# A change to a kernel

A Trainium2 kernel in raw Bass. Each change is traced through the code before it is run; then its result is given, and at the end why.

## The inputs

From the reference program:

~~~python
D_MODEL = 1024
BATCH = 1
SEQ = 512
DEPTH = 2
N_MEM = 256
BLOCK_Q = 128
MIX_WIDTH = D_MODEL
MEM_WIDTH = D_MODEL // 4
MAIN_WIDTH = MIX_WIDTH - MEM_WIDTH
MEM_HEADS = 4
MEM_DIM = MEM_WIDTH // MEM_HEADS
MLA_V = 64
MLA_HEADS = MAIN_WIDTH // MLA_V
MLA_NOPE = 64
MLA_ROPE = 32
MLA_QK = MLA_NOPE + MLA_ROPE
Q_LORA = 384
KV_LORA = 256
ROPE_THETA = 10000.0
MAX_POS_OFFSET = 4096
FOX_DIM = 64
FOX_HEADS = MAIN_WIDTH // FOX_DIM
EPS = 1e-6
N_A = (DEPTH + 1) // 2
N_B = DEPTH // 2
A_IN = Q_LORA + KV_LORA + MLA_ROPE + MEM_WIDTH + MIX_WIDTH
B_IN = 3 * MAIN_WIDTH + FOX_HEADS + MEM_WIDTH + MIX_WIDTH
DEPTH_2 = 1
CHUNK = 64
SSD_HEADS = 16
SSD_HEAD_DIM = 64
SSD_INNER = SSD_HEADS * SSD_HEAD_DIM
SSD_GROUPS = 2
SSD_STATE = 128
SSD_CONV = 4
SSD_SCAN_CHUNK = CHUNK
CONV_DIM = SSD_INNER + 2 * SSD_GROUPS * SSD_STATE
SB_HEADS = 16
SB_HEAD_DIM = 64
SB_INNER = SB_HEADS * SB_HEAD_DIM
SB_BLOCK = 128
N_BRANCH = 2
IN_COLS = sum(IN_SIZES)
_drawn_inputs = setup_inputs
def setup_inputs(seed=0):
    out = dict(first_inputs(seed))
    for name, value in second_inputs(seed + 1).items():
        if name != "x":
            out[name + "_2"] = value
    return out
def setup_inputs(seed=0):
    import zlib
    import numpy as np
    out = dict(_drawn_inputs(seed))
    spreads = {}
    factors = {'norm_post': 4.422,
     'mem_norm': 7.424,
     'q_norm_a': 6.038,
     'kv_norm_a': 3.917,
     'b_gate_2': 46.847,
     'conv_b_2': 17.932,
     'd_skip_2': 139.691,
     'norm_pre_2': 4.692,
     'dt_bias_2': 2.819,
     'a_log_2': 3.979,
     'ssd_norm_2': 23.935,
     'norm_post_2': 7.132}
    for name, (base, spread) in spreads.items():
        noise = np.random.default_rng([zlib.crc32(name.encode()), seed]).standard_normal(out[name].shape)
        drawn = base * np.exp(spread * noise) if base else spread * noise
        out[name] = __import__('jax').numpy.asarray(drawn.astype(out[name].dtype))
    for name, factor in factors.items():
        out[name] = (out[name] * factor).astype(out[name].dtype)
    return out
~~~

## The kernel

This version passes the check below. Parts that the changes do not touch are left out, as marked.

~~~python
from contextlib import ExitStack
import numpy as np
import concourse.bass as bass
from concourse import mybir
P = 128
F32 = mybir.dt.float32
I32 = mybir.dt.int32
BF16 = mybir.dt.bfloat16
F32R = mybir.dt.float32r
ALU = mybir.AluOpType
ACT = mybir.ActivationFunctionType
AX = mybir.AxisListType
ds = bass.ds
D = 1024
T = 512
MB = T // P
# ... lines 17 to 19 left out
MEM_W, MAIN_W = D // 4, D - D // 4
HD = 64
MEM_H, A_H, B_H = MEM_W // HD, MAIN_W // HD, MAIN_W // HD
# ... lines 23 to 29 left out
C_H, C_G, C_N, TAPS = 16, 2, 128, 4
# ... lines 31 to 41 left out
        self.sem, self.total = sem, 0
# ... lines 43 to 48 left out
        self.sem, self.base = sem, base
# ... lines 50 to 59 left out
        self.before = before
# ... lines 61 to 70 left out
        self.evac = evac
# ... lines 72 to 98 left out
        self.add = add
# ... lines 100 to 134 left out
class Sweep:
# ... lines 136 to 149 left out
    def item(self, n):
        p, b = self.steps[n // 2]
        X = self.pairs[p]
# ... lines 153 to 162 left out
def build(nc, i, out):
    ctx = ExitStack()
    with ctx:
        def sb(name, shape, dt=F32):
# ... lines 167 to 169 left out
        bank = [ctx.enter_context(nc.psum_tensor(f"bank{n}", [P, 512], F32)) for n in range(8)]
# ... lines 171 to 176 left out
        junk = sb("junk", [P, D])
        row = sb("row", [P, D])
        ident, tri_le, tri_gt, ones = (sb(n, [P, P]) for n in ("ident", "tri_le", "tri_gt", "ones"))
# ... lines 180 to 183 left out
        small = sb("small", [P, 64])
        eps_t = sb("eps_t", [P, 1])
        one_t = sb("one_t", [P, 1])
# ... lines 187 to 200 left out
        def cut(at, *shape):
            assert at + int(np.prod(shape)) <= ARENA, (at, shape)
            return view(arena, at, *shape)
# ... lines 204 to 223 left out
        lat = cut(L0 + 2560 + 4608, MB, LAT)
        memkT, memv = cut(ARENA - 1024, MEMB, N_MEM), cut(ARENA - 512, MEMB, MEM_W)
# ... lines 226 to 236 stand in the diff
        x_in = [cut(11264 + n * 516, 516) for n in range(2)]
        acc = [cut(11264 + 1032 + n * 512, T) for n in range(2)]
        xcT = cut(0, CONVC, T)
# ... lines 240 to 246 left out
        c_dt, c_u, dtA, acs, tot, eacs, etot, eend = (cut(23552 + n * 64, MB, C_H) for n in range(8))
        segD = [cut(24064 + n * 512, MB, P) for n in range(2)]
        att = [cut(25088 + n * 512, MB, P) for n in range(2)]
        off = cut(26112, T)
        a_neg = sb("a_neg", [P, C_H])
# ... lines 252 to 255 left out
        b_gate = cut(L0, 2 * D)
        g_tmp = [cut(L0 + 2048 + n * 512, T) for n in range(4)]
# ... lines 258 to 264 stand in the diff
        params_first = count("params_first")
        params = count("params")
# ... lines 267 to 274 left out
        C = {n: count(n) for n in (
# ... lines 276 to 284 left out
        def project(w, c0, width, n, groups, product, dst, func=ACT.Copy, loop=False, evac=True, first=0):
            rows = w.shape[0] // P
            kp = min(rows, PIECE // width)
            of_chunk = [(r, min(kp, rows - r)) for r in range(0, rows, kp)]
            of_chunk = of_chunk[first:] + of_chunk[:first]
            piece0, before = len(pieces), products[0]
            for c in range(n):
                pieces.extend((width, r) for _, r in of_chunk)
            products[0] += n * groups * len(of_chunk)
            parity = 1 - last_bank[0] if evac else 0
            banks_free = C["evac"].total - last_bank[1] if evac else C["evac"].total
            last_bank[:] = [(parity + n - 1) % 2, groups if evac else 0]
            return Projection(n=n, groups=groups, width=width, pieces=of_chunk, piece0=piece0, before=before,
                              src=None, product=product, dst=dst, func=func, loop=loop, w=w, c0=c0, parity=parity,
                              banks_free=banks_free, evac=C["evac"].take(n * groups) if evac else None)
# ... lines 300 to 309 left out
        def bank_of(S, s, g):
            return bank[4 * ((S.parity + s) % 2) + g]
        def tokens_by(k0=0):
            def product(x, w, kk, g):
# ... lines 314 to 320 stand in the diff
            return place
        def project_sp(sp, S):
            def emit(k, s):
                for j, (r0, r) in enumerate(S.pieces):
                    q = s * len(S.pieces) + j
                    p = S.piece0 + q
                    if p >= RAW or not isinstance(k, int) or k:
                        sp.wait_ge(w_rest.sem, p - RAW + 1 + S.turn * k)
                    src = S.w.rearrange("(k p) n -> p k n", p=P)[:, r0:r0 + r, ds(S.c0 + (2 * k + s) * S.width, S.width)]
                    sp.dma_start(w_raw[p % RAW][:, 0:r * S.width].rearrange("p (k n) -> p k n", k=r),
# ... lines 331 to 340 left out
        def rest(p, size):
            nc.gpsimd.tensor_tensor(w_lo[p % 2][:, 0:size], w_raw[p % RAW][:, 0:size],
                                    w_hi[p % 2][:, 0:size].bitcast(F32), ALU.subtract).then_inc(w_rest.sem, 1)
# ... lines 344 to 348 left out
        def project_pool(pool, S, early=None):
            def emit(k, s):
                for j in range(len(S.pieces)):
                    q = s * len(S.pieces) + j
                    if early and q >= S.turn - 2:
                        early(q - S.turn + 2)
                    size = piece_size(S, k, q + 2)
                    if size:
                        pool.wait_ge(w_high.sem, S.piece0 + q + 3 + S.turn * k)
                        rest(S.piece0 + q + 2, size)
            chunk_turns(pool, S, emit)
        def project_pe(pe, S, acts=None, ready=None):
            if S.banks_free > 0:
                pe.wait_ge(C["evac"].sem, S.banks_free)
            def emit(k, s):
                if S.evac and (s or not isinstance(k, int) or k):
                    pe.wait_ge(*S.evac(S.groups * (s - 1 + 2 * k)))
                for j, (r0, r) in enumerate(S.pieces):
                    q = s * len(S.pieces) + j
                    p = S.piece0 + q
                    pe.wait_ge(w_rest.sem, p + 1 + S.turn * k)
                    if ready and isinstance(k, int) and k == 0 and s == 0:
                        pe.wait_ge(*ready(sum(n for _, n in S.pieces[:j + 1])))
                    wh, wl = (w[p % 2][:, 0:r * S.width].rearrange("p (k n) -> p k n", k=r) for w in (w_hi, w_lo))
                    for g in range(S.groups):
                        if acts and isinstance(k, int) and k == 0 and q == 0:
                            pe.wait_ge(*acts.normed((g + 1) * len(acts.parts)))
                        for kk in range(r):
                            for t, (x, w) in enumerate(((acts_hi, wh), (acts_hi, wl), (acts_lo, wh))):
                                lhs, rhs = S.product(x, w[:, kk, :], r0 + kk, g)
                                mm = nc.tensor.matmul(bank_of(S, s, g)[0:lhs.shape[1], 0:rhs.shape[1]], lhs, rhs,
                                                      start=j + kk + t == 0,
                                                      stop=j == len(S.pieces) - 1 and kk == r - 1 and t == 2)
                        mm.then_inc(C["product"].sem, 1)
            chunk_turns(pe, S, emit)
        def project_act(act, S, take=None, early=None):
            def emit(k, s):
                last = len(S.pieces) - 1
                for j in range(last):
                    split_ahead_act(act, S, k, s * len(S.pieces) + j)
                for g in range(S.groups if S.evac else 0):
                    act.wait_ge(C["product"].sem, S.done(k, s, g))
                    if take:
# ... lines 392 to 398 stand in the diff
            chunk_turns(act, S, emit)
        norm_stages = []
# ... lines 401 to 426 left out
        def norm_act_step(act, N, m, ready=None, rounds=True):
            if m < N.blocks:
                if ready:
                    act.wait_ge(*ready(m))
                for a, (c0, width) in enumerate(N.norms):
# ... lines 432 to 437 left out
                    nc.scalar.activation(N.stat[:, 8 + n:9 + n], N.stat[:, n:n + 1], ACT.Sqrt,
                                         bias=eps_t[:, :], scale=1.0 / width).then_inc(N.root.sem, 1)
            if rounds and m:
                round_act(act, N, m - 1)
        def norm_pe(pe, N, ready=None):
            for m in range(N.blocks):
                if ready:
                    pe.wait_ge(*ready(m))
                for p, (a, c0, n, _, b0) in enumerate(N.parts):
# ... lines 447 to 451 left out
                    for c in range(n):
                        mm = nc.tensor.transpose(bank[b0 + m][:, c * P:(c + 1) * P],
# ... lines 454 to 489 left out
        def post_stage():
            return PostNorm(sq=C["post_sq"].take(2 * MB), sum=C["post_sum"].take(MB),
                         root=C["post_root"].take(MB), out=C["post_out"].take(3 * MB),
                         add=C["post_add"].take(2 * MB))
        AHEAD = 1
        def post_act(act, O, S, before, N=None):
            act.wait_ge(*before)
            for m in range(MB):
# ... lines 498 to 505 left out
                nc.scalar.activation(stat[:, 32 + m:33 + m], stat[:, 32 + m:33 + m], ACT.Sqrt,
                                     bias=eps_t[:, :], scale=1.0 / D).then_inc(O.root.sem, 1)
# ... lines 508 to 565 left out
        def turn_head(pe, A, k, a, which):
            pe.wait_ge(*A.staged(2 * a + which + 1 + 4 * k))
            buf, n = ((q_in, MB), (k_in, A.keys))[which]
            for b in range(n):
                mm = nc.tensor.transpose(bank[which][0:A.width, b * P:(b + 1) * P],
# ... lines 571 to 578 left out
        def attend_pe(pe, A, then=None):
            def turn(k, a, which):
                turn_head(pe, A, k, a, which)
            def score(k, j):
# ... lines 583 to 588 left out
                mm = nc.tensor.matmul(bank[2 + b][:, 0:n], qT[a][0:A.width, b * P:(b + 1) * P],
                                 kT[a][0:A.width, 0:n], start=True, stop=not A.causal)
                if A.causal:
                    mm = nc.tensor.matmul(bank[2 + b][:, n - P:n], ident_b[:, :], later_keys[:, :],
                                          start=False, stop=True)
                mm.then_inc(A.scores.sem, 1)
            def turn_probs(k, j):
# ... lines 596 to 601 left out
                for c in range(n_keys(A, b)):
                    mm = nc.tensor.transpose(bank[6][:, c * P:(c + 1) * P],
                                             probs[b][:, c * P:(c + 1) * P], ident[:, :])
                mm.then_inc(A.probT.sem, 1)
            def values(k, j):
# ... lines 607 to 613 left out
                for c in range(n):
                    mm = nc.tensor.matmul(bank[7][:, 0:HD], probsT[j % 2][:, c * P:(c + 1) * P],
# ... lines 616 to 640 left out
        def attend_act(act, A, then=None):
            def collect(k, a, which):
                collect_head(act, A, k, a, which)
            def emit(k, last):
                for j in range(8):
# ... lines 646 to 650 left out
                    nc.scalar.activation(probs[b][:, 0:n], bank[2 + b][:, 0:n], ACT.Exp,
                                         bias=stat[:, j:j + 1], accum_out=stat[:, 8 + j:9 + j]
# ... lines 653 to 699 left out
        def sweep_pe(pe, A, turn_in, counts):
            steps = len(A.steps)
            def score(s):
# ... lines 703 to 713 left out
                for e in range(2):
                    mm = nc.tensor.matmul(bank[2 + (2 * s + e) % 4][:, 0:n], X.q(e)[:, b * P:(b + 1) * P],
                                          X.k(e)[:, 0:n], start=True, stop=not X.causal)
                for e in range(2) if X.causal else ():
                    mm = nc.tensor.matmul(bank[2 + (2 * s + e) % 4][:, n - P:n], ident_b[:, :], later_keys[:, :],
                                          start=False, stop=True)
                mm.then_inc(A.scored.sem, 1)
            def turn_w(i):
# ... lines 722 to 726 left out
                for c in range(A.item(i)[4]):
                    mm = nc.tensor.transpose(bank[6 + i % 2][:, c * P:(c + 1) * P],
                                             w2[i % 4][:, c * P:(c + 1) * P], ident[:, :])
                mm.then_inc(A.turned.sem, 1)
            def values(p):
                if not 0 <= p < len(A.pairs):
                    return
                X = A.pairs[p]
# ... lines 735 to 737 left out
                for c in range(X.keys):
                    q0 = c * P if X.causal else 0
                    for e in range(2):
                        mm = nc.tensor.matmul(bank[1][e * HD:(e + 1) * HD, q0:T], X.v(c, e), wT2[e][:, c, q0:T],
# ... lines 742 to 826 left out
        def gated_low(dve, A, c):
# ... lines 828 to 830 left out
            nc.vector.tensor_tensor(acts_lo[:, at, :], gateT[:, at, :], acts_hi[:, at, :].bitcast(F32),
                                    ALU.subtract).then_inc(A.low.sem, 1)
# ... lines 833 to 852 left out
        tb = tokens_by()
# ... lines 854 to 870 left out
        def mem_attend(layer):
            return attend_stage(MEM_H, HD, MEMB, False, HD ** -0.5, head_of(q_mem, HD),
                                head_of(memkv[:, layer], HD), rows_of(memkv[:, layer], HD, MEM_W),
                                none, none, MAIN_W)
# ... lines 875 to 877 left out
        pA_out = project(i["w_out"][0], 0, 512, 2, MB, tb, None, evac=False)
        post = [post_stage()]
# ... lines 880 to 890 stand in the diff
        def half(t, e):
            return t[HD * e:HD * e + HD, :]
        def mem_pair(p):
            return Pair(MEMB, False, lambda e: half(q_memT[:, p], e), lambda e: half(memkT[:, p], e),
                        lambda c, e: memv[:, c, (2 * p + e) * HD:(2 * p + e + 1) * HD], B_H // 2 + p)
        def fox_pair(p):
            return Pair(MB, True, lambda e: half(qT2[p % 2], e), lambda e: half(kT2[p % 2], e),
                        lambda c, e: b_v[:, c, (2 * p + e) * HD:(2 * p + e + 1) * HD], p,
                        lambda e: f_rows[:, 2 * p + e, :], (qk_in.sem, 2 * p + 2), (f_in[p].sem, 32))
        MP = MEM_H // 2
        attB = sweep_stage([mem_pair(p) for p in range(MP)] + [fox_pair(p) for p in range(B_H // 2)])
        def fox_sp(sp):
            S = pB_qk
            for q in range(S.n):
                p = S.piece0 + q
                sp.wait_ge(w_rest.sem, p - RAW + 1)
                c0 = q % 2 * MAIN_W + q // 2 * P
                sp.dma_start(w_raw[p % RAW][:, :].rearrange("p (k n) -> p k n", k=KD),
                             S.w.rearrange("(k p) n -> p k n", p=P)[:, :, c0:c0 + P]).then_inc(w_in[p % RAW].sem, 16)
                if q == 0:
# ... lines 911 to 917 stand in the diff
            def turn_in(n):
                for _ in range(n):
                    q, x = done[0] // 24, done[0] % 24
                    p, kk, t = S.piece0 + q, x // 3, x % 3
# ... lines 922 to 927 left out
                    mm = nc.tensor.matmul(bank[0][:, :], w[:, kk * P:(kk + 1) * P], acts[:, kk, :],
                                          start=x == 0, stop=x == 23)
                    if x == 23:
                        mm.then_inc(C["product"].sem, 1)
# ... lines 932 to 968 left out
        def fox_dve(dve):
            def after(s):
                if s == 4 * (MP + B_H // 2 - 1):
                    dve.wait_ge(C["product"].sem, pB_qk.done_after(0, pB_qk.n - 1, 0))
                if s >= 4 * (MP + B_H // 2 - 1) + 2:
                    gated_low(dve, attB, s - 4 * (MP + B_H // 2 - 1) - 2)
# ... lines 975 to 977 left out
        pB_out = project(i["w_out"][1], 0, 512, 2, MB, tb, None, evac=False, first=3)
        post.append(post_stage())
        pre.append(norm_stage(h, MB, whole, whole_parts, G_PRE[2], pB_out, (gain_in.sem, 32)))
# ... lines 981 to 988 stand in the diff
        pre_qkv = norm_stage(h, MB, whole, whole_parts, G_QKV, pC_ssd, (gain_in.sem, 64))
        pC_v = project(wc, Q0 + 2 * D, 512, 2, MB, tb, to_columns(s_v))
        pC_zs = project(wc, ZS0, 256, 4, 2, by_tokens, to_rows(gateT), ACT.Silu)
        pC_qk = project(wc, Q0, P, 2 * C_H // 2, 1, by_tokens, None, evac=False)
        pC_sb = project(i["w_sb_proj_2"][0], 0, 512, 2, MB, tb, to_columns(y_sb))
        pre_gate = norm_stage(h, MB, whole, whole_parts, G_GATE, pC_sb, (gain_in.sem, 80))
        pC_gate = project(wc, G0, 512, 4, MB, tb, None)
        ytM = norm_stage(y_ssd, MB, [], no_norm, None, pC_gate)
        pC_out = project(i["w_out_2"][0], 0, 512, 2, MB, tb, None, evac=False)
        post.append(post_stage())
# ... lines 999 to 1005 stand in the diff
            "g_sig", "g_merge", "g_done")}
        started = {}
        sem = {n: c.sem for n, c in misc.items()}
        def chain(eng, name):
            def link(ins):
                misc[name].total += 1
                ins.then_inc(sem[name], 1)
                eng.wait_ge(sem[name], misc[name].total)
            return link
# ... lines 1015 to 1017 left out
        def ssd_act(act):
            S = pC_x
            def silu(k, n):
                act.wait_ge(sem["conv_acc"], n + 1 + 4 * k)
                nc.scalar.activation(xcT[:, ds(4 * k + n, 1), :].rearrange("p o t -> p (o t)"),
                                     acc[n % 2], ACT.Silu).then_inc(sem["conv_out"], 1)
            def take(k, s, g):
                n = s * S.groups + g
                if reached(k, n, 2):
                    act.wait_ge(sem["conv_acc"], n - 1 + 4 * k)
                nc.scalar.activation(x_in[n % 2][:, TAPS - 1:TAPS - 1 + T], bank_of(S, s, g)[:, :],
                                     ACT.Copy).then_inc(S.evac.sem, 1)
# ... lines 1030 to 1049 stand in the diff
                def emit_heads(k, last, g=g):
                    for a in range(2):
                        n = GH * g + a
# ... lines 1053 to 1055 left out
                        nc.scalar.activation(att[a].rearrange("p m l -> p (m l)"), bank[4 + a][:, :],
                                             ACT.Exp).then_inc(sem["ssd_exp"], 1)
                turns(act, GH // 2, emit_heads)
            act.wait_ge(sem["ssd_y"], C_H)
            project_act(act, pC_z)
            norm_act(act, ssd_norm, lambda m: (sem["ssd_gated"], m + 1))
            norm_act(act, pre_qkv, rounds=False)
# ... lines 1063 to 1070 stand in the diff
                    pe.wait_ge(sem["xT_out"], f - 3)
                for c in range(4):
                    src = xcT[:, 4 * (f % 2) + c, f // 2 * P:(f // 2 + 1) * P] if f < 2 * MB else \
# ... lines 1074 to 1080 stand in the diff
                                          xcT[:, XC + C_G + g, m * P:(m + 1) * P], start=True, stop=True)
                mm.then_inc(sem["ssd_sc"], 1)
            pe.wait_ge(sem["ssd_dt"], 2)
            for n, w in enumerate((tri_le, ones, tri_gt)):
                mm = nc.tensor.matmul(bank[2][:, n * 64:(n + 1) * 64], w[:, :],
                                      dtA.rearrange("p m h -> p (m h)"), start=True, stop=True)
            mm.then_inc(sem["sums"], 1)
            pe.wait_ge(sem["xT_out"], XT)
            for g in range(C_G):
# ... lines 1090 to 1096 left out
                def diag(k, a, g=g):
# ... lines 1098 to 1102 left out
                    for m in range(MB):
                        mm = nc.tensor.matmul(bank[6 + b][:, m * HD:(m + 1) * HD], att[b][:, m, :],
                                              c_xdt[:, m, ds((n + 2 * k) * HD, HD)], start=True, stop=True)
                    mm.then_inc(sem["ssd_diag"], 1)
# ... lines 1107 to 1115 left out
            pe.wait_ge(sem["ssd_sc_out"], C_G)
            pe.wait_ge(sem["ssd_ready"], 5)
# ... lines 1118 to 1133 left out
            pe.wait_ge(*pC_z.evac(2 * MB))
            norm_pe(pe, ssd_norm)
            project_pe(pe, pC_ssd, ssd_norm)
            pe.wait_ge(*pC_ssd.evac(2 * MB))
            norm_pe(pe, pre_qkv)
        def ssd_pool(pool, link):
            pool.wait_ge(sem["xT_out"], 2 * MB)
# ... lines 1141 to 1145 left out
            pool.wait_ge(sem["ssd_dt"], 2)
            for g in range(C_G):
                def emit(k, last, g=g):
                    for a in range(2):
# ... lines 1150 to 1152 left out
                        nc.gpsimd.tensor_tensor(
                            segD[a], tri_le[:, :].unsqueeze(1).to_broadcast([P, MB, P]),
                            dtA[:, :, ds(n + 2 * k, 1)].to_broadcast([P, MB, P]),
                            ALU.mult).then_inc(sem["ssd_seg_in"], 1)
# ... lines 1157 to 1162 stand in the diff
                for g in range(S.groups):
                    n = s * S.groups + g
                    src, to, taps = x_in[n % 2], acc[n % 2], conv_taps(4 * k + n)
                    dve.wait_ge(*S.evac(n + 1 + 4 * k))
                    if reached(k, n, 2):
                        dve.wait_ge(sem["conv_out"], n - 1 + 4 * k)
                    nc.vector.tensor_scalar(to, src[:, 0:T], taps[0], conv_b[:, ds(4 * k + n, 1)],
                                            ALU.mult, ALU.add).then_inc(sem["conv_in"], 1)
                    for t in range(1, TAPS):
                        dve.wait_ge(sem["conv_in"], 3 * n + t + 12 * k)
# ... lines 1173 to 1185 stand in the diff
                                        bank[g][:, :].rearrange("p (m l) -> p m l", m=MB),
                                        tri_le[:, :].unsqueeze(1).to_broadcast([P, MB, P]),
                                        ALU.mult).then_inc(sem["ssd_sc_out"], 1)
            dve.wait_ge(sem["xT_out"], 2 * MB)
            by_head = "p m (h d) -> p (m h) d"
            link(nc.vector.tensor_tensor(c_xdt.rearrange(by_head, d=HD), c_x.rearrange(by_head, d=HD),
                                         c_dt.rearrange("p m h -> p (m h)").unsqueeze(2).to_broadcast([P, MB * C_H, HD]),
                                         ALU.mult))
            dve.wait_ge(sem["ssd_ready"], 4)
            nb = MB - 1
            nc.vector.tensor_tensor(c_xd[:, 0:nb].rearrange(by_head, d=HD), c_xdt[:, 0:nb].rearrange(by_head, d=HD),
                                    eend[:, 0:nb].rearrange("p m h -> p (m h)").unsqueeze(2).to_broadcast([P, nb * C_H, HD]),
                                    ALU.mult).then_inc(sem["ssd_ready"], 1)
            dve.wait_ge(sem["pool_self"], started["y"])
            for g in range(C_G):
                def weigh(k, a, g=g):
                    n = GH * g + a
                    dve.wait_ge(sem["ssd_exp"], n + 1 + 2 * k)
                    nc.vector.tensor_tensor(att[a], att[a], c_sc[:, g],
                                            ALU.mult).then_inc(sem["ssd_att"], 1)
                def add(k, a, g=g):
# ... lines 1207 to 1209 left out
                    nc.vector.tensor_tensor(y, y, bank[6 + a % 2][:, 0:MB * HD].rearrange("p (m d) -> p m d", m=MB),
                                            ALU.add).then_inc(sem["ssd_y"], 1)
# ... lines 1212 to 1274 left out
        def stick_pe(pe):
            S = pC_qk
            done = [0]
            def turn_in(n):
                for _ in range(n):
# ... lines 1280 to 1282 left out
                    p, kk, t = S.piece0 + q, x // 3, x % 3
# ... lines 1284 to 1289 left out
                    mm = nc.tensor.matmul(bank[0][:, :], w[:, kk * P:(kk + 1) * P], acts[:, kk, :],
# ... lines 1291 to 1294 left out
            def score(s):
# ... lines 1296 to 1306 left out
                for e in range(2):
                    mm = nc.tensor.matmul(bank[2 + (2 * s + e) % 4][:, n - P:n], ident_b[:, :], not_before[:, :],
                                          start=False, stop=True)
                mm.then_inc(sem["z"], 1)
            def turn_w(i):
# ... lines 1312 to 1317 left out
                for c in range(b + 1):
                    mm = nc.tensor.transpose(bank[6 + i % 2][:, c * P:(c + 1) * P],
                                             w_[i % 4][:, c * P:(c + 1) * P], ident[:, :])
                mm.then_inc(sem["turned_w"], 1)
            def values(p):
# ... lines 1323 to 1327 left out
                for c in range(MB):
                    for e in range(2):
                        mm = nc.tensor.matmul(bank[1][e * HD:(e + 1) * HD, c * P:T],
# ... lines 1331 to 1401 left out
        def stick_dve(dve):
# ... lines 1403 to 1428 left out
            for c in range(PAIRS):
                dve.wait_ge(sem["y_hi"], c + 1)
                dve.wait_ge(sem["s_y"], c + 1)
                nc.vector.tensor_tensor(acts_lo[:, c, :], gateT[:, c, :], acts_hi[:, c, :].bitcast(F32),
                                        ALU.subtract).then_inc(sem["y_lo"], 1)
# ... lines 1434 to 1445 left out
        def gates_dve(dve):
            S = pC_gate
            dve.wait_ge(row_in.sem, 64)
            def merge(n):
# ... lines 1450 to 1453 left out
                if c < 2:
                    nc.vector.tensor_tensor(y, y, t, ALU.mult).then_inc(sem["g_done"], 1)
                else:
                    nc.vector.tensor_tensor(t, y_sb[:, m, c % 2 * 512:c % 2 * 512 + 512], t,
                                            ALU.mult).then_inc(sem["g_merge"], 1)
                    dve.wait_ge(sem["g_merge"], n - 2 * MB + 1)
                    nc.vector.tensor_tensor(y, y, t, ALU.add).then_inc(sem["g_done"], 1)
            dve.wait_ge(*pC_sb.evac(2 * MB))
            for n in range(4 * MB):
# ... lines 1463 to 1466 left out
                nc.vector.tensor_tensor(g_tmp[m], bank_of(S, c, m)[:, :], b_gate[:, c * 512:(c + 1) * 512],
                                        ALU.add).then_inc(S.evac.sem, 1)
# ... lines 1469 to 1474 left out
        def _(sp):
            for m in range(MB):
                sp.dma_start(h[:, m, :], i["x"][0, m * P:(m + 1) * P, :]).then_inc(loaded_x[m].sem, 16)
            project_sp(sp, pA_lat)
            sp.dma_start(mem_in, i["mem"][0].rearrange("(m p) d -> p m d", p=P)).then_inc(loaded_mem.sem, 16)
# ... lines 1480 to 1486 stand in the diff
                project_sp(sp, S)
            for m in range(MB):
                sp.wait_ge(*post[2].add(2 * m + 2))
                sp.dma_start(out[0, m * P:(m + 1) * P, :], h[:, m, :]).then_inc(stored.sem, 16)
            sp.wait_ge(stored.sem, 16 * MB)
        @block.gpsimd
        def _(pool):
            link = chain(pool, "pool_self")
            for t, v in ((ident, 0.0), (tri_le, 1.0), (tri_gt, 1.0), (ident_b, 0.0),
# ... lines 1496 to 1533 left out
            project_pool(pool, pA_out)
            post_pool(pool, post[0])
            pool.dma_start(row[:, :], i["norm_post"][1:2, :].partition_broadcast(P)).then_inc(row_in.sem, 16)
            for S in (pB_v, pB_f, pB_qm, pB_gate, pB_qk):
                project_pool(pool, S)
            pool.wait_ge(*attB.lowest(8 * (MP + 1)))
# ... lines 1540 to 1547 stand in the diff
            pool.wait_ge(sem["ssd_y"], C_H)
            pool.wait_ge(sem["ssd_ready"], 5)
            pool.dma_start(G_QKV, i["norm_pre_2"].partition_broadcast(P)).then_inc(gain_in.sem, 16)
            for S in (pC_z, pC_ssd, pC_v, pC_zs, pC_qk):
                project_pool(pool, S)
            pool.wait_ge(sem["s_out"], C_H // 2)
# ... lines 1554 to 1560 left out
        def _(act):
# ... lines 1562 to 1568 left out
            with nc.allow_non_contiguous_dma("a few parameters, once"):
                act.dma_start(pos_i[:, :], i["positions"].rearrange("o (m p) -> p (o m)", p=P)).then_inc(params.sem, 16)
                act.dma_start(G_MEM, i["mem_norm"].partition_broadcast(P)).then_inc(gain_first.sem, 16)
                act.dma_start(G_LAT[:, 0:Q_LORA], i["q_norm_a"].partition_broadcast(P)).then_inc(gain_first.sem, 16)
                act.dma_start(G_LAT[:, Q_LORA:], i["kv_norm_a"].partition_broadcast(P)).then_inc(gain_first.sem, 16)
# ... lines 1574 to 1580 stand in the diff
            act.wait_ge(sem["rope_ang"], 1)
            nc.scalar.activation(trig, turned, ACT.Sin).then_inc(sem["rope_trig"], 1)
            project_act(act, pA_qm)
            norm_act(act, pre_mem, lambda m: (loaded_mem.sem, 16), rounds=False)
            project_act(act, pA_gate)
            norm_act(act, latent, rounds=False)
            round_all_act(act, pre_mem)
            for S in p_mem:
                project_act(act, S)
            round_all_act(act, latent)
            project_act(act, pA_q)
            project_act(act, pA_kv, early=lambda: enter_act(act, attA))
# ... lines 1593 to 1595 left out
            nc.scalar.preload_act_table_set("sqrt_and_others")
            project_act(act, pA_out)
            post_act(act, post[0], pA_out, latent.sq(2 * MB), pre[1])
# ... lines 1599 to 1607 stand in the diff
            nc.scalar.preload_act_table_set("sqrt_and_others")
            project_act(act, pB_out)
            post_act(act, post[1], pB_out, pre[1].sq(MB), pre[2])
            ssd_act(act)
            project_act(act, pC_v)
            project_act(act, pC_zs)
            stick_act(act)
            norm_act(act, pre_gate, rounds=False)
            project_act(act, pC_sb)
# ... lines 1617 to 1623 left out
        def _(dve):
            link = chain(dve, "dve_self")
            dve.wait_ge(consts.sem, 1)
            norm_dve(dve, pre[0])
            dve.wait_ge(params.sem, 16 * 5)
# ... lines 1629 to 1650 left out
            dve.wait_ge(sem["conv_turned"], 1)
            link(nc.vector.tensor_copy(conv_kb[:, :, :].rearrange("p t c -> p (t c)"), bank[7][:, 0:(TAPS + 1) * CONVC]))
            def rotate(x1, x2, y1, y2, c, s, t):
                for n, (x, f) in enumerate(((x1, c), (x2, s), (x2, c), (x1, s))):
                    ins = nc.vector.tensor_tensor(t[n], x, f, ALU.mult)
# ... lines 1656 to 1665 left out
            for m in range(MB):
                v = a_q[:, m, :].rearrange("p (h c) -> p h c", c=QK_A)
                x1, x2 = v[:, :, NOPE:NOPE + HALF], v[:, :, NOPE + HALF:QK_A]
                b = [trig[:, n, m, :].unsqueeze(1).to_broadcast([P, A_H, HALF]) for n in (1, 0)]
                ins = rotate(x1, x2, x1, x2, b[0], b[1], [t[:, m * A_H:(m + 1) * A_H, :] for t in rot])
            ins.then_inc(sem["rope_done"], 1)
            attend_dve(dve, attA)
# ... lines 1673 to 1685 stand in the diff
            stick_dve(dve)
            norm_dve(dve, pre_gate)
# ... lines 1688 to 1691 left out
        def _(pe):
# ... lines 1693 to 1700 left out
            nc.tensor.transpose(bank[7][:, 0:rows], conv_rows[:, :], ident[0:rows, 0:rows]).then_inc(sem["conv_turned"], 1)
# ... lines 1702 to 1708 left out
            project_pe(pe, pA_kv)
# ... lines 1710 to 1715 left out
            project_pe(pe, pA_out, ytA)
            norm_pe(pe, pre[1])
# ... lines 1718 to 1731 stand in the diff
            pe.wait_ge(*attB.gated(len(attB.pairs)))
            project_pe(pe, pB_out, ready=attB.low)
# ... lines 1734 to 1736 left out
            project_pe(pe, pC_v, pre_qkv)
            project_pe(pe, pC_zs)
            pe.wait_ge(*pC_zs.evac(2 * MB))
            stick_pe(pe)
            pe.wait_ge(sem["s_y"], C_H // 2)
            project_pe(pe, pC_sb, ready=lambda n: (sem["y_lo"], n))
# ... lines 1743 to 1760 left out
~~~

## The check

Each version is built for the chip and then run in the instruction-level simulator with its race detector on. The run must end, and the outputs must be finite and agree with the reference within bounds. A version can fail by a data race, a semaphore race, a deadlock, NaN or inf, wrong values, a read of memory that it has not written, or a refusal by the build. The simulator fills memory that was never written with NaN and refuses most reads of bytes that still belong to an earlier tile. The race detector takes semaphore waits and drains, with what follows from them, as order. Queue order serves between TensorE's matmuls and transposes, except in the row-tile case below; on another engine it does not order a compute instruction's write after an earlier compute instruction's read, whatever the distance. It also counts as data races, when nothing orders them, two engines on one PSUM bank and 32-partition quadrant, reads included; two matmuls from different row tiles of one tiling mode into one bank and quadrant; and two Pool instructions in which different Q7 cores both read or both write the same 16 partitions, the cores being counted from each operand's start partition. A wait on an engine's compute instruction covers its earlier compute instructions. Most reads of SBUF or PSUM bytes last written under another tensor's name are refused, padding included.

## Change 1, to the kernel above

~~~diff
--- before.py
+++ after.py
@@ -226,11 +226,12 @@
         q_memT = cut(ARENA - 3072, 2, T)
         gateT = cut(W0, KD, T)
         b_v = cut(L0, MB, MAIN_W)
-        b_f, b_t, b_u = (cut(6144 + n * 48, MB, B_H) for n in range(3))
         P0 = L0 + MB * MAIN_W
         qT2 = [cut(P0 + n * 512, T) for n in range(2)]
         kT2 = [cut(P0 + 1024 + n * 512, T) for n in range(2)]
         far = [cut(P0 + 2048 + n * 512, T) for n in range(2)]
+        f_pre, f_log = far[0][0:B_H], far[1][0:B_H]
+        f_sum = junk[0:B_H, 0:T]
         f_rows = cut(17920, B_H, T)
         w2 = [cut(4096 + n * 512, T) for n in range(4)]
         wT2 = [cut(n * 2048, MB, T) for n in range(2)]
@@ -258,7 +259,7 @@
         G_PRE = [cut(at, D) for at in (0, 14336, 17920)]
         G_MEM, G_LAT, G_SSD = cut(1024, D), cut(2048, Q_LORA + KV_LORA), cut(24064, D)
         G_QKV, G_GATE = cut(11264, D), cut(L0 + 4096, D)
-        bf_row, dtb_row = small[:, 0:B_H], small[:, 12:28]
+        bf_col, dtb_row = small[0:B_H, 60:61], small[:, 12:28]
         alog_row, dskip_row = small[:, 28:44], small[:, 44:60]
         loaded_x = [count(f"loaded_x{m}") for m in range(MB)]
         loaded_mem = count("loaded_mem")
@@ -314,7 +315,7 @@
                 return x[:, k0 + kk, g * P:(g + 1) * P], w
             return product
         def by_tokens(x, w, kk, g):
-            return w[:, g * P:(g + 1) * P], x[:, kk, :]
+            return w[:, g * P:min((g + 1) * P, w.shape[1])], x[:, kk, :]
         def to_columns(dst, c0=0):
             def place(S, k, s, g):
                 return dst[:, g, ds((2 * k + s) * S.width + c0, S.width)]
@@ -392,7 +393,8 @@
                         take(k, s, g)
                     else:
                         to = S.dst(S, k, s, g)
-                        nc.scalar.activation(to, bank_of(S, s, g)[:, 0:to.shape[1]], S.func).then_inc(S.evac.sem, 1)
+                        nc.scalar.activation(to, bank_of(S, s, g)[0:to.shape[0], 0:to.shape[1]],
+                                             S.func).then_inc(S.evac.sem, 1)
                 if early and s == S.n - 1:
                     early()
                 split_ahead_act(act, S, k, s * len(S.pieces) + last)
@@ -880,11 +882,10 @@
         pre.append(norm_stage(h, MB, whole, whole_parts, G_PRE[1], pA_out, (gain_in.sem, 16)))
         wb = i["w_in_b"][0]
         pB_v = project(wb, 2 * MAIN_W, 384, 2, MB, tb, to_columns(b_v))
-        pB_f = project(wb, 3 * MAIN_W, B_H, 1, MB, tb, to_columns(b_f))
+        pB_f = project(wb, 3 * MAIN_W, B_H, 1, 1, by_tokens, lambda S, k, s, g: f_pre)
         pB_qm = project(wb, 3 * MAIN_W + B_H, MEM_W, 1, 2, by_tokens, to_rows(q_memT))
         pB_gate = project(wb, 3 * MAIN_W + B_H + MEM_W, 256, 4, 2, by_tokens, to_rows(gateT), ACT.Silu)
         pB_qk = project(wb, 0, P, B_H, 1, by_tokens, None, evac=False)
-        sum_bank = bank_of(pB_gate, 0, MB - 1)
         qk_in = count("qk_in")
         f_out = count("f_out")
         f_in = [count(f"f_in{n}") for n in range(B_H // 2)]
@@ -911,7 +912,7 @@
                     sp.wait_ge(f_out.sem, 1)
                 for a in range(2) if q % 2 else ():
                     a += q - 1
-                    sp.dma_start(f_rows[:, a, :], junk[a:a + 1, 0:T].unsqueeze(1).to_broadcast([1, P, T])).then_inc(f_in[q // 2].sem, 16)
+                    sp.dma_start(f_rows[:, a, :], f_sum[a:a + 1, :].unsqueeze(1).to_broadcast([1, P, T])).then_inc(f_in[q // 2].sem, 16)
         def fox_pe(pe):
             S = pB_qk
             done = [0]
@@ -981,8 +982,10 @@
         wc = i["w_in_2"][0]
         Z0, X0, DT0, Q0 = 0, INNER, INNER + CONV, INNER + CONV + C_H
         ZS0, G0 = Q0 + 3 * D, Q0 + 4 * D
+        dtT = junk[0:C_H, 0:T]
+        pC_dt = project(wc, DT0, C_H, 1, 1, by_tokens, lambda S, k, s, g: dtT)
+        dt_bank = bank_of(pC_dt, 0, 3)
         pC_x = project(wc, X0, 256, 6, 2, by_tokens, None, loop=True)
-        pC_dt = project(wc, DT0, C_H, 1, MB, tb, to_columns(c_dt))
         pC_z = project(wc, Z0, 512, 2, MB, tb, to_columns(c_x), ACT.Silu)
         ssd_norm = norm_stage(c_y, MB, [(0, 512), (512, 512)], [(0, 0, 4, 0, 0), (1, 512, 4, 4, 4)], G_SSD, pC_z, (gain_in.sem, 64))
         pC_ssd = project(i["w_ssd_proj_2"][0], 0, 512, 2, MB, tb, to_columns(y_ssd))
@@ -999,7 +1002,7 @@
         misc = {n: count(n) for n in (
             "pool_self", "dve_self", "act_self", "rope_ang", "rope_trig", "rope_done", "kr_done",
             "gates_in", "gates_exp", "gates_log", "sums", "sums_out",
-            "conv_turned", "conv_in", "conv_acc", "conv_out", "xT_turned", "xT_out", "ssd_dt", "ssd_sc", "ssd_sc_out",
+            "conv_turned", "dt_turned", "conv_in", "conv_acc", "conv_out", "xT_turned", "xT_out", "ssd_dt", "ssd_sc", "ssd_sc_out",
             "ssd_seg", "ssd_seg_in", "ssd_exp", "ssd_att", "ssd_diag", "ssd_y", "ssd_state",
             "ssd_prev", "ssd_off", "ssd_off_out", "ssd_ready", "ssd_gated",
             "z", "qk", "sig", "scan", "scan_one", "w", "turned_w", "wT", "s_out", "s_y", "y_hi", "y_lo",
@@ -1030,20 +1033,20 @@
                 if reached(k, n, 1):
                     silu(k, n - 1)
             act.wait_ge(*pre[2].normed(1))
+            project_act(act, pC_dt)
+            act.wait_ge(sem["ssd_dt"], 1)
+            nc.scalar.activation(acs, acs, ACT.Exp).then_inc(sem["ssd_ready"], 1)
+            act.wait_ge(sem["ssd_ready"], 1)
+            nc.scalar.activation(acs, acs, ACT.Ln, bias=one_t[:, :]).then_inc(sem["ssd_ready"], 1)
+            nc.scalar.activation(a_neg[:, :], alog_row, ACT.Exp).then_inc(sem["ssd_ready"], 1)
             project_act(act, S, take)
             silu(S.n // 2 - 1, 3)
-            project_act(act, pC_dt)
             for f in range(XT):
                 act.wait_ge(sem["xT_turned"], f + 1)
                 to = c_x[:, f // 2, f % 2 * 512:f % 2 * 512 + 512] if f < 2 * MB else \
                     c_B[:, f - 2 * MB].rearrange("p m n -> p (m n)")
                 nc.scalar.activation(to, bank[4 + f % 4][:, :], ACT.Copy).then_inc(sem["xT_out"], 1)
-            act.wait_ge(sem["ssd_dt"], 1)
-            nc.scalar.activation(acs, acs, ACT.Exp).then_inc(sem["ssd_ready"], 1)
-            act.wait_ge(sem["ssd_ready"], 1)
-            nc.scalar.activation(acs, acs, ACT.Ln, bias=one_t[:, :]).then_inc(sem["ssd_ready"], 1)
-            nc.scalar.activation(a_neg[:, :], alog_row, ACT.Exp).then_inc(sem["ssd_ready"], 1)
-            act.wait_ge(sem["sums"], 2)
+            act.wait_ge(sem["sums"], 1)
             nc.scalar.activation(cut(23552 + 5 * 64, 3 * MB * C_H), bank[2][:, 0:3 * MB * C_H],
                                  ACT.Exp).then_inc(sem["ssd_ready"], 1)
             for g in range(C_G):
@@ -1063,8 +1066,13 @@
             project_act(act, pC_ssd)
             round_all_act(act, pre_qkv)
         def ssd_pe(pe):
+            project_pe(pe, pC_dt)
+            pe.wait_ge(*pC_dt.evac(1))
+            for m in range(MB):
+                mm = nc.tensor.transpose(dt_bank[:, m * C_H:(m + 1) * C_H], dtT[:, m * P:(m + 1) * P],
+                                         ident[0:C_H, 0:C_H])
+            mm.then_inc(sem["dt_turned"], 1)
             project_pe(pe, pC_x)
-            project_pe(pe, pC_dt)
             pe.wait_ge(sem["conv_out"], CONVC)
             for f in range(XT):
                 if f >= 4:
@@ -1074,7 +1082,6 @@
                         xcT[:, XC + f - 2 * MB, c * P:(c + 1) * P]
                     mm = nc.tensor.transpose(bank[4 + f % 4][:, c * P:(c + 1) * P], src, ident[:, :])
                 mm.then_inc(sem["xT_turned"], 1)
-            pe.wait_ge(*pC_dt.evac(MB))
             for g in range(C_G):
                 for m in range(MB):
                     mm = nc.tensor.matmul(bank[g][:, m * P:(m + 1) * P], xcT[:, XC + g, m * P:(m + 1) * P],
@@ -1157,6 +1164,14 @@
                 turns(pool, GH // 2, emit)
         def ssd_dve(dve, link):
             S = pC_x
+            dve.wait_ge(sem["dt_turned"], 1)
+            link(nc.vector.tensor_tensor(c_u, dt_bank[:, 0:MB * C_H].rearrange("p (m h) -> p m h", m=MB),
+                                         dtb_row.unsqueeze(1).to_broadcast([P, MB, C_H]), ALU.add))
+            nc.vector.scalar_tensor_tensor(acs, c_u, -1.0, c_u, ALU.mult, ALU.min).then_inc(sem["ssd_dt"], 1)
+            dve.wait_ge(sem["ssd_ready"], 3)
+            link(nc.vector.scalar_tensor_tensor(c_dt, c_u, 0.0, acs, ALU.max, ALU.add))
+            nc.vector.scalar_tensor_tensor(dtA, c_dt, -1.0, a_neg[:, :].unsqueeze(1).to_broadcast([P, MB, C_H]),
+                                           ALU.mult, ALU.mult).then_inc(sem["ssd_dt"], 1)
             for b in range(2):
                 link(nc.vector.memset(x_in[b][:, 0:TAPS - 1], 0.0))
             def emit(k, s):
@@ -1173,13 +1188,6 @@
                         ins = nc.vector.scalar_tensor_tensor(to, src[:, t:t + T], taps[t], to, ALU.mult, ALU.add)
                         ins.then_inc(sem["conv_in" if t < TAPS - 1 else "conv_acc"], 1)
             chunk_turns(dve, S, emit)
-            dve.wait_ge(*pC_dt.evac(MB))
-            link(nc.vector.tensor_tensor(c_u, c_dt, dtb_row.unsqueeze(1).to_broadcast([P, MB, C_H]), ALU.add))
-            nc.vector.scalar_tensor_tensor(acs, c_u, -1.0, c_u, ALU.mult, ALU.min).then_inc(sem["ssd_dt"], 1)
-            dve.wait_ge(sem["ssd_ready"], 3)
-            link(nc.vector.scalar_tensor_tensor(c_dt, c_u, 0.0, acs, ALU.max, ALU.add))
-            nc.vector.scalar_tensor_tensor(dtA, c_dt, -1.0, a_neg[:, :].unsqueeze(1).to_broadcast([P, MB, C_H]),
-                                           ALU.mult, ALU.mult).then_inc(sem["ssd_dt"], 1)
             for g in range(C_G):
                 dve.wait_ge(sem["ssd_sc"], g + 1)
                 nc.vector.tensor_tensor(c_sc[:, g],
@@ -1480,7 +1488,7 @@
             for S in (pA_qm, pA_gate, *p_mem, pA_q, pA_kv, pA_out, pB_v, pB_f, pB_qm, pB_gate):
                 project_sp(sp, S)
             fox_sp(sp)
-            for S in (pB_out, pC_x, pC_dt, pC_z, pC_ssd, pC_v, pC_zs):
+            for S in (pB_out, pC_dt, pC_x, pC_z, pC_ssd, pC_v, pC_zs):
                 project_sp(sp, S)
             stick_sp(sp)
             for S in (pC_sb, pC_gate, pC_out):
@@ -1540,8 +1548,8 @@
             pool.dma_start(G_PRE[2], i["norm_pre_2"].partition_broadcast(P)).then_inc(gain_in.sem, 16)
             project_pool(pool, pB_out)
             post_pool(pool, post[1])
+            project_pool(pool, pC_dt)
             project_pool(pool, pC_x)
-            project_pool(pool, pC_dt)
             ssd_pool(pool, link)
             pool.wait_ge(sem["ssd_seg"], C_H)
             pool.dma_start(G_SSD, i["ssd_norm_2"].partition_broadcast(P)).then_inc(gain_in.sem, 16)
@@ -1574,7 +1582,8 @@
                 act.dma_start(conv_rows[0:TAPS * CONVC, :], i["conv_w_2"][0].rearrange("t (c p) -> (t c) p", p=P)).then_inc(loaded_conv.sem, 16)
                 act.dma_start(conv_rows[TAPS * CONVC:(TAPS + 1) * CONVC, :],
                               i["conv_b_2"][0].rearrange("(c p) -> c p", p=P)).then_inc(loaded_conv.sem, 16)
-                for n, r in (("b_f", bf_row), ("dt_bias_2", dtb_row), ("a_log_2", alog_row), ("d_skip_2", dskip_row)):
+                act.dma_start(bf_col, i["b_f"].rearrange("o h -> h o")).then_inc(params.sem, 16)
+                for n, r in (("dt_bias_2", dtb_row), ("a_log_2", alog_row), ("d_skip_2", dskip_row)):
                     act.dma_start(r, i[n].partition_broadcast(P)).then_inc(params.sem, 16)
             project_act(act, pA_lat)
             act.wait_ge(params.sem, 16 * 5)
@@ -1599,9 +1608,9 @@
             project_act(act, pB_v)
             project_act(act, pB_f)
             act.wait_ge(sem["gates_in"], 1)
-            nc.scalar.activation(b_t, b_t, ACT.Exp).then_inc(sem["gates_exp"], 1)
+            nc.scalar.activation(f_log, f_log, ACT.Exp).then_inc(sem["gates_exp"], 1)
             act.wait_ge(sem["gates_exp"], 1)
-            nc.scalar.activation(b_t, b_t, ACT.Ln, bias=one_t[:, :]).then_inc(sem["gates_log"], 1)
+            nc.scalar.activation(f_log, f_log, ACT.Ln, bias=one_t[0:B_H, :]).then_inc(sem["gates_log"], 1)
             project_act(act, pB_qm, lambda k, s, g: scaled_rows(pB_qm, s, g))
             project_act(act, pB_gate)
             fox_act(act)
@@ -1673,13 +1682,13 @@
             attend_dve(dve, attAm)
             norm_dve(dve, ytA)
             post_dve(dve, post[0], (row_in.sem, 16), pre[1])
-            dve.wait_ge(*pB_f.evac(MB))
-            link(nc.vector.tensor_tensor(b_f, b_f, bf_row.unsqueeze(1).to_broadcast([P, MB, B_H]), ALU.add))
-            nc.vector.scalar_tensor_tensor(b_t, b_f, -1.0, b_f, ALU.mult, ALU.min).then_inc(sem["gates_in"], 1)
+            dve.wait_ge(*pB_f.evac(1))
+            link(nc.vector.tensor_scalar(f_pre, f_pre, bf_col, None, ALU.add))
+            nc.vector.scalar_tensor_tensor(f_log, f_pre, -1.0, f_pre, ALU.mult, ALU.min).then_inc(sem["gates_in"], 1)
+            link(nc.vector.tensor_scalar(f_pre, f_pre, -1.0, 0.0, ALU.mult, ALU.max))
             dve.wait_ge(sem["gates_log"], 1)
-            nc.vector.scalar_tensor_tensor(b_u, b_f, 0.0, b_t, ALU.min, ALU.subtract).then_inc(sem["gates_in"], 1)
-            dve.wait_ge(sem["sums"], 1)
-            nc.vector.tensor_scalar(junk[0:B_H, 0:T], sum_bank[0:B_H, :], -1.0, None, ALU.mult).then_inc(f_out.sem, 1)
+            link(nc.vector.tensor_tensor(f_log, f_pre, f_log, ALU.add))
+            nc.vector.tensor_tensor_scan(f_sum, f_log, f_log, 0.0, ALU.add, ALU.bypass).then_inc(f_out.sem, 1)
             fox_dve(dve)
             post_dve(dve, post[1], (row_in.sem, 32), pre[2])
             ssd_dve(dve, link)
@@ -1718,14 +1727,6 @@
             project_pe(pe, pB_v, pre[1])
             project_pe(pe, pB_f)
             project_pe(pe, pB_qm)
-            pe.wait_ge(*pB_f.evac(MB))
-            pe.wait_ge(sem["gates_in"], 2)
-            for m in range(MB):
-                for c in range(m + 1):
-                    mm = nc.tensor.matmul(sum_bank[0:B_H, m * P:(m + 1) * P], b_u[:, c, :],
-                                          (tri_le if c == m else ones)[:, :], start=c == 0, stop=c == m)
-            mm.then_inc(sem["sums"], 1)
-            pe.wait_ge(f_out.sem, 1)
             project_pe(pe, pB_gate)
             pe.wait_ge(*pB_gate.evac(2 * MB))
             fox_pe(pe)
~~~

### Trace

1. Hunks in diff order.
- Buffers: `b_f/b_t/b_u` go. `f_pre`, `f_log` are the first 12 partitions of `far[0]`, `far[1]`; `f_sum` is `junk[0:12, 0:512]`.
- `bf_row` becomes `bf_col = small[0:12, 60:61]`.
- `by_tokens` clamps its slice; the evacuation slices partitions by `to.shape[0]`.
- `pB_f` becomes one group, `by_tokens`, into `f_pre`. `sum_bank` goes. The DMA reads `f_sum`.
- `pC_dt` is created before `pC_x`, one group, into `dtT = junk[0:16, 0:512]`; `dt_bank` and semaphore `dt_turned` are new.
- `ssd_act`, `ssd_pe`, `ssd_dve`, the SP list and the Pool list move dt first; the `sums` wait drops from 2 to 1.
- `b_f` loads as a column. The gate chain becomes four `f_pre`/`f_log` steps on VectorE and a scan; the PE prefix-sum block and its waits go.

2. Shapes of `pB_f`. `w[:, kk, :]` is [128,12], so lhs is `w[:, 0:12]` and rhs is [128,512]. The output is `bank[0:12, 0:512]`, 512 fp32, one bank. The evacuation target `f_pre` is [12,512], so `bank_of(...)[0:12, 0:512]` matches. The other users have 128-partition targets and 128-column slices, so the clamp changes nothing there. `pC_dt` gives [16,512] in the same way.

3. Does `bf_col` clash or miscount? The used columns are 12:28, 28:44 and 44:60; column 60 is beyond them. `params` gets positions, `b_f` and three rows, so 5 x 16, which matches `dve.wait_ge(params.sem, 16 * 5)`. The [1,12] to [12,1] DMA stands inside the non-contiguous allowance.

4. PE block removed. Its waits were `pB_f.evac(MB)`, `gates_in` 2 and `f_out` 1; it raised `sums` to 1. The only printed later reader of `sums` is ACT, now at 1, raised by the `bank[2]` matmuls. The remaining `gates_in` wait is ACT's at 1, and one increment exists. `fox_sp` still waits for `f_out` 1 before the row DMAs. With `sum_bank` gone there is no bank of `pB_gate` left to protect.

5. The gate chain on VectorE, with real order:
- D1: `tensor_scalar(f_pre, f_pre, bf_col, None, ALU.add)`, through `link`, which increments `dve_self` and then waits for it.
- D2: `scalar_tensor_tensor(f_log, f_pre, -1.0, f_pre, ...)` reads `f_pre` and increments `gates_in` to 1.
- D3: `link(nc.vector.tensor_scalar(f_pre, f_pre, -1.0, 0.0, ALU.mult, ALU.max))` writes `f_pre`.
Is D3's write ordered after D2's read of the same 12 x 512 fp32 elements? The body of `link` issues the instruction first, then `ins.then_inc(sem[name], 1)`, then `eng.wait_ge(...)`. Its wait therefore stands behind D3. The wait in front of D2 belongs to D1 and says nothing of D2. Between D2 and D3 there is no `dve.wait_ge`: the wait for `gates_in` 1 is on ACT, and VectorE's wait for `gates_log` comes after D3. Nothing in the printed lines orders the pair.

6. Could queue order close it? The check states that on an engine other than TensorE queue order does not order a write after an earlier read, whatever the distance. The Trainium skill's page "VectorE: DVE Perf Modes" describes a DRAIN after each op but warns that it is a start-to-start gap, not a data-visibility fence, so it supplies no semaphore order either. Both are engine instructions on the same addresses, with D2 reading and D3 writing. The pair stands unordered on every schedule. The old chain wrote the separate `b_u` after the `gates_log` wait, so it had no such pair.

7. Rest of the chain. ACT runs Exp after `gates_in` 1 and Ln after `gates_exp` 1. VectorE waits for `gates_log` 1, forms `f_log = f_pre + f_log` with `link`, then scans into `f_sum`. The value is max(-f,0) + log(1+exp(-|f|)), which is minus log-sigmoid, and its running sum along 512 tokens equals the old negated sum. The scan depends on D3 through that `link`, and its output lies in `junk`. The other uses of `far` are left out and are not guessed at.

8. dt banks. `pB_out` has `evac=False`, so parity is 0 and `last_bank` is [1, 0]. `pC_dt` then gets parity 0, product in bank 0, and `dt_bank` is bank 3; `last_bank` becomes [0, 1]. `pC_x` gets parity 1 with groups 2: banks 4,5 and 0,1. Does it touch bank 3 while VectorE reads `dt_bank`? It does not. The later `bank[2]` matmuls wait for `ssd_dt` 2, behind that read. Before chunk s=1 writes bank 0, PE waits for `S.evac(0)`, which includes the evacuation of `pC_dt`.

9. dt transposes. Each takes [16,128] with `ident[0:16, 0:16]` into `dt_bank[:, 16m:16m+16]`, four of them ending in `dt_turned` 1, after `pC_dt.evac(1)`. VectorE waits for it. Cycle test: ACT finishes `pC_dt`, waits for `ssd_dt` 1; VectorE needs `dt_turned`; PE needs only the evacuation already issued. VectorE then waits for `ssd_ready` 3, given by ACT's Exp, Ln and `a_neg`, all before `project_act(act, S, take)`. No cycle appears.

10. dt chain on VectorE. `c_u` is written with `link`, read into `acs`, and not rewritten in these lines; `c_dt` and `dtA` are separate, and `dtA` follows a `link`. This chain does not repeat the pattern of step 5. The counts `ssd_ready` 4 and 5 keep their meaning. SP, Pool, ACT and PE all take `pC_dt` before `pC_x`, matching the creation order; pieces are 1, then two per chunk.

11. Weighing. The arithmetic, bank choice and semaphore counts close in the printed lines. What stays open is D2 reading `f_pre` and D3 overwriting it on VectorE with no wait between. It is present on every schedule and comes in the second layer, before any of the dt changes. The forecast is that the race detector reports a data race on `far[0]` partitions 0 to 11.

Verdict before the run: it fails with a data race (chance of passing: 6 in 100).

### Result

The version passed the check. It also gave the right result on a Trainium2 chip.

## Why change 1 passed

A near version deadlocked:

~~~text
DeadlockException: Deadlock detected!
simulate(): machine quiescent with 25 timeline(s) still parked — deadlock:
  The program has branches, so an instruction said to be still to come may never run.
  Core 0: ACT is stuck at I-2453 (Activation, kernel.py:1050): sums (Sem171) is 1 and must be >= 2. Everything found on this core that adds to it has run; PE I-9686 (Matmult, kernel.py:1092) is the last in program order.
  Core 0: DVE is stuck at I-4960 (TensorTensor, kernel.py:1204): ssd_ready (Sem193) is 3 and must be >= 4. ACT I-2453 (Activation, kernel.py:10
~~~

From that version to this one:

~~~diff
--- before.py
+++ after.py
@@ -1047,5 +1047,5 @@
                     c_B[:, f - 2 * MB].rearrange("p m n -> p (m n)")
                 nc.scalar.activation(to, bank[4 + f % 4][:, :], ACT.Copy).then_inc(sem["xT_out"], 1)
-            act.wait_ge(sem["sums"], 2)
+            act.wait_ge(sem["sums"], 1)
             nc.scalar.activation(cut(23552 + 5 * 64, 3 * MB * C_H), bank[2][:, 0:3 * MB * C_H],
                                  ACT.Exp).then_inc(sem["ssd_ready"], 1)
~~~

The easiest place to break was the semaphore `sums`. Before the change it was raised twice: once by the removed TensorE prefix-sum block, and once by the `bank[2]` matmuls in `ssd_pe`. With that block gone, one increment remains, so ACT must wait for 1. `act.wait_ge(sem["sums"], 1)` does that.

The near version kept 2. Its message shows `sums` at 1 with everything that adds to it already run. ACT therefore never issues the `Exp` that raises `ssd_ready` to 4, and VectorE stops at 3, at `dve.wait_ge(sem["ssd_ready"], 4)`. The differing line is that ACT wait. The rule is arithmetic from the code: a wait may not exceed the increments that remain. Lowering it is sound because the `bank[2]` group is the only printed producer left, so 1 means all three sums are written.

The next risk is `f_pre`, read by the `f_log` instruction and overwritten by the following VectorE instruction with no wait between. The runs report no race and a correct chip result. The Trainium skill's page "VectorE: DVE Perf Modes" says the next op does not start until the pipe empties, but adds that an op that is not held starts earlier. Its measured stale cases are reads after writes. The page therefore neither shows this overwrite to be harmful nor guarantees that it is safe; the chip run only shows a right result. The stated check rule would count the pair, and no printed line shows why it was not reported.

The trace in hindsight. Step 11 went wrong. Step 5 is true: it found no wait between `nc.vector.scalar_tensor_tensor(f_log, f_pre, -1.0, f_pre, ...)` and `link(nc.vector.tensor_scalar(f_pre, f_pre, -1.0, 0.0, ALU.mult, ALU.max))`. Step 11 assumed that this must be reported as a race. Step 6 used the page's warning that the DRAIN is no visibility fence, but the measured cases behind that warning are reads after writes; here an earlier read precedes a write over the same elements. The check's sentence on queue order supports step 6, and yet the run reported no race. The printed code does not reconcile the two, so near certainty was too strong, though the doubt was reasonable.

Step 4 visited the place that decided the near version and counted `sums` correctly. Steps 8 and 9 also recount correctly: `pC_dt` in bank 0, `dt_bank` as bank 3, and `pC_x` in banks 4, 5, 0 and 1.

To carry over. When a block that increments a shared semaphore is removed, recount every later wait on it against the increments that remain. When citing the skill page, keep a VectorE write after an earlier read apart from a read after a write, because the page's measured stale cases are only the latter; the check's stated rule does not take queue order as order for a write after an earlier read either.
